# A change to a kernel

A Trainium2 kernel in Tile. Each change is traced through the code before it is run; then its result is given, and at the end why.

## The inputs

From the reference program:

~~~python
D_MODEL = 1024
BATCH = 1
SEQ = 512
DEPTH = 2
CHUNK = 64
RMS_EPS = 1e-6
DN_WIDTH = D_MODEL // 2
DN_DHEAD = 128
DN_HEADS = DN_WIDTH // DN_DHEAD
DN_CONV = 4
SA_WIDTH = D_MODEL // 4
SA_DHEAD = 64
SA_HEADS = SA_WIDTH // SA_DHEAD
SA_DKV = SA_DHEAD
IDX_HEADS = 4
IDX_DHEAD = 64
IDX_TOPK_MAX = 256
Q_BLOCK = 128
HG_WIDTH = D_MODEL // 4
HG_DHEAD = 64
HG_HEADS = HG_WIDTH // HG_DHEAD
D_MIX = DN_WIDTH + SA_WIDTH + HG_WIDTH
D_FF = 2816
FFN_CONV = 3
SPLIT_SIZES = (DN_WIDTH, DN_WIDTH, DN_WIDTH, DN_WIDTH, DN_HEADS, DN_HEADS,
               SA_WIDTH, SA_DKV, SA_DKV, IDX_HEADS * IDX_DHEAD, IDX_DHEAD, IDX_HEADS,
               HG_WIDTH, HG_WIDTH, HG_WIDTH, HG_WIDTH)
D_IN = sum(SPLIT_SIZES)
SPLIT_POINTS = tuple(int(p) for p in np.cumsum(SPLIT_SIZES)[:-1])
HEAD_DIM = 64
LRU_WIDTH = D_MODEL // 2
LRU_BLOCKS = LRU_WIDTH // HEAD_DIM
SB_HEADS = D_MODEL // 256
FOX_HEADS = D_MODEL // 256
SB_WIDTH = SB_HEADS * HEAD_DIM
CONV_WIDTH = 4
LRU_C = 8.0
def setup_inputs(seed=0):
    out = dict(first_inputs(seed))
    for name, value in second_inputs(seed + 1).items():
        if name != "x":
            out[name + "_2"] = value
    return out
def setup_inputs(seed=0):
    import zlib
    import numpy as np
    out = dict(_drawn_inputs(seed))
    spreads = {}
    factors = {'hg_lb': 7.337,
     'hg_norm': 2.996,
     'b_fgate_2': 34.216,
     'conv_b_2': 2.889,
     'b_rgate_2': 57.214,
     'b_igate_2': 32.888,
     'g_qk_2': 3.513}
    for name, (base, spread) in spreads.items():
        noise = np.random.default_rng([zlib.crc32(name.encode()), seed]).standard_normal(out[name].shape)
        drawn = base * np.exp(spread * noise) if base else spread * noise
        out[name] = __import__('jax').numpy.asarray(drawn.astype(out[name].dtype))
    for name, factor in factors.items():
        out[name] = (out[name] * factor).astype(out[name].dtype)
    return out
~~~

## The kernel

This version passes the check below. Parts that the changes do not touch are left out, as marked.

~~~python
from contextlib import ExitStack, contextmanager
import numpy as np
import concourse.bass as bass
import concourse.tile as tile
from concourse import mybir
F32 = mybir.dt.float32
F32R = mybir.dt.float32r
I32 = mybir.dt.int32
AF = mybir.ActivationFunctionType
ALU = mybir.AluOpType
AX = mybir.AxisListType
PSUM = bass.MemoryType.PSUM
MUL, ADD, SUB, MAX, MIN = ALU.mult, ALU.add, ALU.subtract, ALU.max, ALU.min
# ... lines 14 to 16 left out
NEG = -1.0e30
EPS = 1.0e-6
WBLK = 8
ALL = slice(0, 512)
HALVES = (slice(0, 256), slice(256, 512))
# ... lines 22 to 37 left out
TOKC = 332
NT2 = 16
FX0 = 12
TOKC2 = 516
def constants():
    p = np.arange(128)[:, None]
    ph = p % 64
# ... lines 45 to 57 stand in the diff
    c2.append(np.concatenate([one(np.broadcast_to(p == h, (128, 128))) for h in range(4)], 1))
    return np.eye(128, dtype=np.float32), np.concatenate(c1, 1), np.concatenate(c2, 1)
_ID, _K1, _K2 = constants()
WPRI = 100000
TOPC, HGC = 2.4, 0.34
FXC, SBC = 2.97, 0.28
CLK2 = {"F": 7.0, "S": 32.0, "U": 93.0}
# ... lines 65 to 73 left out
M1B = dict(mm=2, dn=3, sc=1, cx=2)
SCB = ("sc", "sc")
DOB = "sc"
TOPO = (1, 2, 3)
ATB = ("dn", "dn", "cx")
HFF = ([(f"g{d}", 1) for d in range(8)], [(f"g{d}", 1, 1) for d in range(8, 12)])
CLK = {"A": 10.94, "B": 55.01, "C": 60.87, "G": 117.0, "D": 49.46}
def build(tc, a, out, layers=(0, 1), blocks=(1, 2), parts=None, dbg=None):
    nc = tc.nc
    V, A, PE, G = nc.vector, nc.scalar, nc.tensor, nc.gpsimd
    es = ExitStack()
    ent = es.enter_context
    pers = ent(tc.tile_pool(name="pers", bufs=1))
    wp = ent(tc.tile_pool(name="wp", bufs=2))
# ... lines 88 to 91 left out
    psum = ent(tc.tile_pool(name="psum", bufs=1, space=PSUM, reuse_waits="tile"))
    drp = ent(tc.tile_pool(name="drp", bufs=1, space=bass.MemoryType.DRAM))
    def tt(o, x, y, op):
        return V.tensor_tensor(o, x, y, op=op)
    def ts(o, x, s1, op0, s2=None, op1=None):
        if op1 is None:
            return V.tensor_scalar(o, x, s1, None, op0=op0)
        return V.tensor_scalar(o, x, s1, s2, op0=op0, op1=op1)
    def stt(o, x, s, y, op0, op1):
        return V.scalar_tensor_tensor(o, x, s, y, op0=op0, op1=op1)
    def act(o, x, f, **kw):
        return A.activation(o, x, f, **kw)
    def mm(o, l, r, start=True, stop=True, **kw):
        return PE.matmul(o, l, r, start=start, stop=stop, **kw)
    def bc(x, n):
        return x.unsqueeze(len(x.shape)).to_broadcast([*x.shape, n])
    def dump(name, ap):
        if dbg is not None and name in dbg:
# ... lines 110 to 119 left out
        return psum.tile([128, 512], F32, tag=f"b{b}", name=name)
    def pst(tag="cx", name="ps"):
        turn = state["banks"][tag]
        turn.append(turn.pop(0))
        return bank(turn[-1], name)
# ... lines 125 to 135 left out
    ident = pers.tile([128, 128], F32, name="ident")
    ones = pers.tile([128, 1], F32, name="ones")
# ... lines 138 to 150 left out
    def c1(l, n, i=0, w=1):
# ... lines 152 to 154 left out
    def split_w(src, shape_n, tiles=None, ahead=WPRI):
        with tc.high_priority(offset=WPRI):
            st = wp.tile([128, WBLK * 128], F32, name="wst", bufs=3)
            nc.sync.dma_start(st[:, :shape_n].rearrange("p (k c) -> p k c", k=src.shape[1]), src)
        with tc.high_priority(offset=ahead):
            hi, lo = tiles or [wp.tile([128, WBLK * 128], F32R, name=n, bufs=2) for n in ("whi", "wlo")]
# ... lines 161 to 164 left out
    def lin(ps, blocks_, xs, order=None):
        n = sum(kt for _, kt, _ in blocks_)
        i = 0
        for k0, kt, src in blocks_:
            hi, lo = src if isinstance(src, tuple) else split_w(src, kt * 128)
# ... lines 170 to 177 left out
    def lin_tok(pss, src, c0, c1_, width, xs):
        n = c1_ - c0
        kb = (WBLK * 128) // n
        for k0 in range(0, KD, kb):
            kt = min(kb, KD - k0)
            hi, lo = split_w(src[:, k0:k0 + kt, c0:c1_], kt * n)
# ... lines 184 to 203 left out
        def slot(self, c=ALL):
# ... lines 205 to 212 left out
            self.q = self.pool.tile([128, 512], F32, tag=tag2, name="sq", bufs=bufs2)
# ... lines 214 to 217 left out
        def cols(self, ps, col, c=ALL):
# ... lines 219 to 230 left out
    def row_of(r, t, c=ALL):
        pr = pst(name="psr")
# ... lines 233 to 255 left out
    def make_h(nxt, d, x, row, pool, tags, c=ALL):
        hl = new_h(d)
        hi, lo, x, row = hl[0][:, c], hl[1][:, c], x[:, c], row[:, c]
# ... lines 259 to 276 left out
    def leave1(pool, l, full, tail, mgs, xs, tags, hts, nxt):
# ... lines 278 to 309 left out
        def update(i):
            c = HALVES[i]
            for d in range(KD):
                G.tensor_tensor(mgs[d][:, c], mgs[d][:, c], rbrow[:, c], op=MUL)
                tt(xs[d][:, c], xs[d][:, c], mgs[d][:, c], ADD)
                if nxt is None:
                    nc.sync.dma_start(out[:, d, c], xs[d][:, c])
                else:
                    make_h(nxt, d, xs[d], row, pool, hts[0], c)
                yield 1.0
        overlap(range(KD - nt, KD), part, take, rows, update, nxt, heads(pool, hts[1]))
        return xs, [new_h(d) for d in range(KD)], row
    class Mixed:
# ... lines 323 to 333 left out
        def finish(self, xs, nxt, hws):
# ... lines 335 to 338 left out
            def update(i):
                c = HALVES[i]
                row_of(rstd(self.yy.cols(pst(name="psn"), 0, c)), rbrow, c)
                yield 2.0
                for d in range(KD):
                    (V if d % 2 else G).tensor_tensor(mgs[i][d], mgs[i][d], rbrow[:, c], op=MUL)
                    tt(xs[d][:, c], xs[d][:, c], mgs[i][d], ADD)
                    if nxt is None:
                        nc.sync.dma_start(out[:, d, c], xs[d][:, c])
                    else:
                        make_h(nxt, d, xs[d], row, pool, (), c)
                    yield 1.0
# ... lines 351 to 369 left out
    def overlap(ds, part, take, rows, update, nxt, hws, early=False, lag=ROWC, half=0):
# ... lines 371 to 384 left out
    def heads(pool, tags):
        tiles = [None] * (4 - sum(n for _, _, n in tags) // 2)
        each = [t[:, i] for tag, bufs, n in tags
                for t in [pool.tile([128, n, WBLK * 128], F32R, tag=tag, name="hw", bufs=bufs)] for i in range(n)]
        return tiles + [each[i:i + 2] for i in range(0, len(each), 2)]
# ... lines 390 to 418 left out
    class Leave2:
# ... lines 420 to 436 left out
        def update(self, i):
            for d in range(KD if self.nxt else 0):
                make_h(self.nxt, d, self.xs[d], self.row, self.pool, self.hts[0], HALVES[i])
                yield 1.0
# ... lines 441 to 444 left out
        held = {}
# ... lines 446 to 451 left out
        held, pss = {}, {}
# ... lines 453 to 467 left out
    def ffn1(l, xs, hs, rb, nxt):
        with phase(f"f1_{l}", mm=6, cx=2) as R:
# ... lines 470 to 472 left out
            for j in range(NF):
# ... lines 474 to 476 left out
                for nt, ps in up_pair(wu, j, hs):
# ... lines 478 to 480 left out
                    act(c, u, AF.Copy, scale=c1(l, "fconv", 3 * nt + 2))
                    stt(c[:, 1:], u[:, :511], c1(l, "fconv", 3 * nt + 1), c[:, 1:], MUL, ADD)
                    stt(c[:, 2:], u[:, :510], c1(l, "fconv", 3 * nt), c[:, 2:], MUL, ADD)
                    y.append(c)
# ... lines 485 to 488 left out
                gs.append((g[:, 0], g[:, 1]))
# ... lines 490 to 495 left out
            tags = [((f"acc{i}", 1), ("sqx", 1) if i == 2 else ("sq", 2)) for i in range(3)]
            return leave1(R, l, down, (2, halves(lambda d: blocks_down(wd, d), gs, held3())), mgs, xs,
                          tags, HFF, nxt)
    def held3(pool=None):
        pairs = [[H[d + i].rearrange("p a t -> p (a t)") for i in range(2)] for d in range(0, KD, 2)]
        if pool is not None:
            pairs[:2] = heads(pool, [("hw0", 1, 2), ("hw1", 1, 2)])[2:]
        return pairs[:3], (None, None, pairs[3])
    def up_pair(w, j, hs):
        for i, nt in enumerate((j, NF + j)):
            yield nt, lin(pbig(), blocks_up(w, nt), hs) if j > 1 else state["head"][2 * j + i]
    def mix1(l, xs, hs, rb, nxt):
        with phase(f"m1_{l}", **M1B) as R:
            return mix1_in(l, xs, hs, nxt, R)
    def mix1_in(l, xs, hs, nxt, R):
        KC = R.tile([128, _K1.shape[1]], F32, name="k1c", bufs=1)
        with tc.high_priority(offset=WPRI):
# ... lines 513 to 521 stand in the diff
            return m.unsqueeze(1).to_broadcast([128, n, 64])
        if state["x"] == "sbuf":
            xd = drp.tile([128, KD, 512], F32, name=f"xd{l}")
            for d in range(KD):
                nc.sync.dma_start(xd[:, d], xs[d])
        else:
            xd = a["xT"]
        wt = a["w1t"][l]
        def proj(nt):
            return lin(pst("mm", "psl"), blocks_up(wt, nt), hs)
        N1 = R.tile([128, 4, TOKC], F32, name="n1", bufs=1)
        def tokens():
            pss = [pst(t, "pst") for t in ("mm", "mm", "cx", "dn")]
            lin_tok(pss, a["w1n"][l], 0, TOKC, TOKC, hs)
            for j in range(4):
                act(N1[:, j], pss[j][:, :TOKC], AF.Copy)
        om = [None] * 8
        def out_tile(k):
            if om[k] is None:
# ... lines 541 to 543 left out
        def dsa_index():
            qi = [R.tile([128, 512], F32, name=f"qi{t}", bufs=1) for t in range(2)]
            for q, ps in zip(qi, state["head"]):
                act(q, ps, AF.Copy)
            kk = R.tile([128, 512], F32, name="kk", bufs=1)
            act(kk, state["head"][2], AF.Copy)
            ks = R.tile([128, 512], F32, name="ks", bufs=1)
            nc.gpsimd.dma_start(ks[0:64], kk[64:128])
            nc.gpsimd.dma_start(ks[64:128], kk[0:64])
            sa.update(qi=qi, k=(kk, ks), ki=(ks, kk))
        def dsa_scores():
            wis = R.tile([128, 4, 4], F32, name="wis", bufs=1)
            ts(wis, N1[:, :, 328:332], 0.0625, MUL)
            for blk in TOPO:
                n = 128 * (blk + 1)
                w = R.tile([128, n], F32, name=f"sc{blk}", bufs=1)
                for h in range(4):
                    hf = slice(64 * (h % 2), 64 * (h % 2) + 64)
                    ps = pst()
                    mm(ps[:, :n], sa["qi"][h // 2][hf, blk * 128:blk * 128 + 128], sa["ki"][h % 2][hf, :n])
                    r = R.tile([128, 512], F32, name="dt", bufs=2)
                    act(r[:, :n], ps[:, :n], AF.Relu)
                    wi = wis[:, blk, h:h + 1]
                    if h == 0:
                        ts(w, r[:, :n], wi, MUL)
# ... lines 569 to 574 left out
        def dsa_top():
            for blk in TOPO:
# ... lines 577 to 582 left out
                ts(w, w, -2.5e38, ALU.is_gt, NEG, MUL)
                sa["b", blk] = w
        def dsa_q():
            sa["q"] = []
            for t in range(2):
                q = R.tile([128, 512], F32, tag=f"qi{t}", name=f"bq{t}", bufs=1)
                act(q, proj(BQ0 + t), AF.Copy, scale=0.125)
                sa["q"].append(q)
                yield 5.2
        def dsa_attend(t, blk):
            n = 128 * (blk + 1)
            q0 = slice(blk * 128, blk * 128 + 128)
            po = pst(ATB[2], name="pso")
            for hh in range(2):
                hf = slice(64 * hh, 64 * hh + 64)
                ps = pst(ATB[0])
                mm(ps[:, :n], sa["q"][t][hf, q0], sa["k"][hh][hf, :n])
                p = softmax(R, ps, n, sa["b", blk][:, :n])
                yield FBC * (1.6 + 0.6 * blk)
                pt = transpose_blocks(R, p, blk + 1, ATB[1])
                yield 1.0 + 0.2 * blk
                for kb in range(blk + 1):
                    mm(po[hf, :128], N1[:, kb, 256:320], pt[:, kb * 128:kb * 128 + 128], start=kb == 0,
                       stop=kb == blk)
                yield 0.2 + 0.2 * blk
            act(sa["q"][t][:, q0], po[:, :128], AF.Copy)
        dn = {}
        def dn_gates():
# ... lines 611 to 613 left out
            tt(z, N1[:, :, 324:328], c1(l, "dtb", 0, 4).unsqueeze(1).to_broadcast([128, 4, 4]), ADD)
            e = s16("de")
            act(e, z, AF.Abs)
            act(e, e, AF.Exp, scale=-1.0)
            act(e, e, AF.Ln, bias=1.0)
            stt(z, z, 0.0, e, MAX, ADD)
            ea = s16("dea")
            act(ea[:, 0], c1(l, "alog", 0, 4), AF.Exp)
            g = s16("dg")
            tt(g, z, ea[:, 0].unsqueeze(1).to_broadcast([128, 4, 4]), MUL)
            ts(g, g, -1.0, MUL)
            be = s16("dbe")
            act(be, N1[:, :, 320:324], AF.Tanh, scale=0.5)
            ts(be, be, 0.5, MUL, 0.5, ADD)
            bh = s16("dbh")
# ... lines 629 to 643 stand in the diff
            w = lambda t: c1(l, "dconv", (h * 3 + i) * 4 + t)
            y = R.tile([128, 512], F32, name="dy", bufs=2)
            act(y, ps, AF.Copy, scale=w(3))
            for t in range(3):
                s_ = 3 - t
# ... lines 649 to 735 stand in the diff
            for lv in range(1, 6):
# ... lines 737 to 805 stand in the diff
            act(sqv, src, AF.Square)
            v = sm.tile([128, 8], F32, name="v8")
            V.tensor_reduce(v[:, :n], sqv, axis=AX.X, op=ADD)
            ts(v[:, :n], v[:, :n], 1.0 / w, MUL, eps_, ADD)
            tt(O, src, bc(rsqrt(v[:, :n], n), w), MUL)
        def dn_out(p, j, O, r):
            for hh in range(2):
                act(O[:, hh], O[:, hh], AF.Copy, scale=r[:, 4 * (j % 2) + 2 * p + hh:4 * (j % 2) + 2 * p + hh + 1])
            po = pst(DOB)
            for hh in range(2):
# ... lines 816 to 824 stand in the diff
                split(out_tile(h), of32[:, hh], slice(j * 128, j * 128 + 128))
        def gate_tile(nt, dst):
            ps = proj(nt)
            y = R.tile([128, 512], F32, name="du", bufs=2)
            act(y, ps, AF.Tanh, scale=0.5)
            stt(dst, y, 1.0, ps, ADD, MUL)
        hg = {}
        def hg_in():
# ... lines 833 to 835 left out
            else:
                e = R.tile([128, 2, 2], F32, name="hle", bufs=1)
                raw = c1(l, "lb", 0, 4).rearrange("p (l t) -> p l t", t=2)
                tt(lb[:, 2:4], raw[:, 0], raw[:, 1], MAX)
                tt(e, raw, lb[:, 2:4].unsqueeze(1).to_broadcast([128, 2, 2]), SUB)
                act(e, e, AF.Exp)
                tt(lb[:, 0:2], e[:, 0], e[:, 1], ADD)
                V.reciprocal(lb[:, 0:2], lb[:, 0:2])
                tt(lb[:, 0:2], lb[:, 0:2], e[:, 1], MUL)
            ts(lb[:, 2:4], lb[:, 0:2], -1.0, MUL, 1.0, ADD)
            sc = R.tile([128, 512], F32, tag="R2", name="hsc", bufs=1)
# ... lines 847 to 854 stand in the diff
                th = R.tile([128, 512], F32, tag="du", name="th", bufs=2)
                act(th, ps, AF.Tanh, scale=0.5)
                stt(q, th, 1.0, ps, ADD, MUL)
                hg["q", t] = q
                yield 5.2
            for t in range(2):
                act(f[:, t], proj(CF0 + t), AF.Sigmoid)
                yield 5.2
            for t in range(2):
                ts(f[:, t], f[:, t], lb[:, 2 + t:3 + t], MUL, lb[:, t:t + 1], ADD)
                k = ks[:, t]
                ts(k, f[:, t], -1.0, MUL, 1.0, ADD)
# ... lines 867 to 872 left out
        def hg_intra(t):
            q, k, B = hg["q", t], hg["k", t], hg["B", t]
            At = R.tile([128, 8, 64], F32, tag="t1", name="hA", bufs=2)
            V.memset(At, 0.0)
            hg["A", t] = At
            for lv in range(6, -1, -1):
                if lv < 6:
                    h = 1 << lv
                    d = R.tile([128, 512], F32, tag="dy", name="hd", bufs=2)
                    v = lambda x: x.rearrange("p (n e c) -> p n e c", e=2, c=h)
                    Bv, dv = v(B), v(d)
                    ref = bc(Bv[:, :, 0, h - 1], h)
                    tt(dv[:, :, 0], ref, Bv[:, :, 0], SUB)
                    tt(dv[:, :, 1], Bv[:, :, 1], ref, SUB)
                    act(d, d, AF.Exp)
                    tt(dv[:, :, 0], dv[:, :, 0], v(k)[:, :, 0], MUL)
                    tt(dv[:, :, 1], dv[:, :, 1], v(q)[:, :, 1], MUL)
                    L, Rr, mask = d, d, kc[f"l{lv}"]
                else:
                    L, Rr, mask = k, q, kc["id"]
                for hh in range(2):
                    ps = pst()
                    kf = slice(64 * hh, 64 * hh + 64)
                    for n in range(8):
                        j, par = divmod(n, 2)
                        c = slice(n * 64, n * 64 + 64)
                        mm(ps[64 * par:64 * par + 64, j * 64:j * 64 + 64], L[kf, c], Rr[kf, c])
                    V.copy_predicated(At[:, 4 * hh:4 * hh + 4], rep8(mask, 4).bitcast(I32),
                                      ps[:, :256].rearrange("p (m c) -> p m c", c=64))
                yield HGC
        def hg_state(t):
# ... lines 904 to 906 left out
            d = R.tile([128, 512], F32, tag="dy", name="hd", bufs=2)
# ... lines 908 to 912 left out
            e = R.tile([128, 512], F32, tag="dy", name="hqd", bufs=2)
# ... lines 914 to 918 left out
            kdn = R.tile([128, 4, 128], F32, tag="R2", name="hkd", bufs=1)
            act(kdn.rearrange("p j k -> p (j k)"), pt, AF.Copy)
            pk = [pst(), pst()]
            for n in range(7):
                j, par = divmod(n, 2)
# ... lines 924 to 929 left out
            for n in range(1, 7):
                j, par = divmod(n, 2)
# ... lines 932 to 934 left out
        def hg_out(t, gs):
            po = pst(name="pho")
            At, Ss, e = hg["A", t], hg["S", t], hg["qd", t]
            for n in range(8):
                j, par = divmod(n, 2)
# ... lines 940 to 943 left out
            O = R.tile([128, 512], F32, tag="dy", name="hO", bufs=2)
            act(O, po, AF.Copy)
            Ov = O.rearrange("p (j h v) -> p j h v", h=2, v=64)
            for hh in range(2):
                kf = slice(64 * hh, 64 * hh + 64)
                pq = pst()
                for n in range(1, 8):
                    j, par = divmod(n, 2)
                    mm(pq[64 * par:64 * par + 64, j * 64:j * 64 + 64], e[kf, n * 64:n * 64 + 64], Ss[kf, n])
                pv = pq[:, :256].rearrange("p (j v) -> p j v", v=64)
                tt(Ov[0:64, 1:, hh], Ov[0:64, 1:, hh], pv[0:64, 1:], ADD)
                tt(Ov[64:128, :, hh], Ov[64:128, :, hh], pv[64:128], ADD)
            head_rms(O.rearrange("p (h d) -> p h d", d=64), O.rearrange("p (h d) -> p h d", d=64), 8, 64, 4 * EPS)
            pt = pst()
            for j in range(4):
                PE.transpose(pt[:, j * 128:j * 128 + 128], O[:, j * 128:j * 128 + 128], ident)
            stt(gs, pt, hg["gn"], gs, MUL, MUL)
            dump(f"oc{t}", gs)
        gn = R.tile([128, 2], F32, name="gn", bufs=1)
        ts(gn, col[1, l][:, C1["dnorm"]:C1["dnorm"] + 2], 0.5, MUL)
        dn["gn"], hg["gn"] = gn[:, 0:1], gn[:, 1:2]
        dn["z"] = False
        dn["v"] = R.tile([128, 16], F32, name="ov", bufs=1)
        zs = {}
# ... lines 968 to 973 left out
        def outputs():
            while not dn["z"]:
                yield 1.0
            for j in range(4):
                if j % 2 == 0:
                    while not {("O", 0, j + 1), ("O", 1, j + 1)} <= set(dn):
                        yield 1.0
                    v = sm.tile([128, 8], F32, name="ov")
                    ts(v, dn["v"][:, 4 * j:4 * j + 8], 1.0 / 128, MUL, EPS, ADD)
                    r = rsqrt(v, 8)
                for p in range(2):
                    dn_out(p, j, dn["O", p, j], r)
                    yield 2.0
                if j == 1:
                    done.add("delta")
        def gates():
            yield from dsa_q()
            for t in range(2):
                gs = R.tile([128, 512], F32, name="hgs", bufs=2)
                gate_tile(CG0 + t, gs)
# ... lines 994 to 1008 stand in the diff
                yield from hg_intra(t)
                yield from hg_state(t)
                hg_out(t, hg["gs", t])
                yield 5.0
            while not dn["z"]:
                yield 1.0
# ... lines 1015 to 1021 stand in the diff
            return lin((pst("mm", "psl") if state["mixer"] else pbig())[:, c], wo(d, c),
                       [(hi[:, c], lo[:, c]) for hi, lo in om])
        mixed = Mixed(R, l, mgs, part, [(("P", 1), ("dsq", 2)), (("R2", 1), ("dsq", 2)), (("t1", 2), ("dt", 2))])
        def first_half():
            while not {"delta", "sparse0", "sparse1", "hgrn"} <= done:
                yield 0.5
            yield from mixed.products(0)
# ... lines 1029 to 1031 left out
        def sparse(t):
            while len(sa.get("q", ())) < 2 or ("U", 1) not in dn:
                yield 0.5
            yield ATC * t
            for blk in range(4):
                while ("b", blk) not in sa:
                    yield 0.5
                yield from dsa_attend(t, blk)
                if blk % 2:
                    while not dn["z"]:
                        yield 1.0
                    c = HALVES[blk // 2]
                    split(out_tile(4 + t), sa["q"][t][:, c], c)
                    done.add(f"sparse{t}")
        state["mixer"] = True
        dsa_index()
        tokens()
        dn_gates()
        weave((CLK["A"], delta(0)), (CLK["B"], delta(1)), (CLK["C"], recurrence()), (CLK["G"], gates()), (CLK["D"], scores()), (0.0, sparse(0)), (0.0, sparse(1)),
              (0.0, outputs()), (0.0, first_half()))
        state["mixer"] = False
        for c in HALVES:
# ... lines 1054 to 1061 stand in the diff
        mx = sm.tile([128, 4], F32, name="mx")
        V.tensor_tensor_reduce(lg, ps[:, :n], bias, 1.0, -3.0e38, ADD, MAX, mx[:, 0:1])
        ts(mx[:, 1:2], mx[:, 0:1], -1.0, MUL)
        state["exp"] = act(lg, lg, AF.Exp, bias=mx[:, 1:2], accum_out=mx[:, 2:3])
        V.reciprocal(mx[:, 3:4], mx[:, 2:3])
        ts(lg, lg, mx[:, 3:4], MUL)
        return lg
    def transpose_blocks(R, p, nb, tag="cx"):
        pt = pst(tag)
        for kb in range(nb):
            PE.transpose(pt[:, kb * 128:kb * 128 + 128], p[:, kb * 128:kb * 128 + 128], ident)
        t = R.tile([128, 512], F32, name="pT", bufs=2)
        act(t[:, :nb * 128], pt[:, :nb * 128], AF.Copy)
        return t
    mods = {}
    def ada_row(pool):
        t = pool.tile([128, D], F32, name="crow", bufs=1)
        if "c" not in state:
            nc.sync.dma_start(t, a["c"].to_broadcast([128, D]))
# ... lines 1081 to 1086 left out
    def ada_step(l, n, row):
        if (l, "raw") not in mods:
            mods[l, "raw"] = pers.tile([128, 72], F32, name=f"mod{l}")
        st = wp.tile([128, WBLK * 128], F32, name="wst", bufs=3)
        nc.sync.dma_start(st, a["w_ada"][l, n])
        V.scalar_tensor_tensor(st, st, 1.0, row, op0=MUL, op1=MUL, accum_out=mods[l, "raw"][:, n:n + 1])
    ended = set()
    def ada_end(l, j):
        ended.add((l, j))
        m = mods[l, "raw"]
        r = slice(24 * j, 24 * j + 24)
        tt(m[:, r], m[:, r], c2(l, "bada", 24 * j, 24), ADD)
        sc, gt = m[:, 24 * j + 8:24 * j + 16], m[:, 24 * j + 16:24 * j + 24]
        stt(sc, sc, 1.0, c2(l, "gnorm", 8 * j, 8), ADD, MUL)
        f = 1.0 if j == 1 else 0.5
        ts(gt, gt, f, MUL, f, ADD)
# ... lines 1103 to 1151 left out
    def mix2_in(l, xs, hs, nxt, R):
        KC = R.tile([128, _K2.shape[1]], F32, name="k2c", bufs=1)
        with tc.high_priority(offset=WPRI):
            nc.sync.dma_start(KC, a["k2"])
        o = 0
        kc = {}
# ... lines 1158 to 1181 left out
        def attend(p, nb, hh, po, v0, q0):
            hf = slice(64 * hh, 64 * hh + 64)
# ... lines 1184 to 1189 left out
        def fox_in():
            pq = pst()
# ... lines 1192 to 1194 left out
            for i in range(4):
                ps = state["head"][i]
                tag, bufs = (("nsq", 2), ("nsq", 2), ("nacc", 1), ("pT", 2))[i]
                sq = R.tile([128, 512], F32, tag=tag, name="nsq", bufs=bufs)
# ... lines 1199 to 1207 left out
            for i in range(4):
                e = R.tile([128, 8, 64], F32, name="fe", bufs=2)
                V.tensor_copy(e, bc(r[:, 8 * i:8 * i + 8], 64))
                pr = pst()
# ... lines 1212 to 1217 left out
        def fox_gates():
# ... lines 1219 to 1231 left out
            one = R.tile([4, 512], F32, name="f1", bufs=1)
# ... lines 1233 to 1235 left out
            pn = pst()
# ... lines 1237 to 1247 left out
        def fox_attend(h):
            t, hh = divmod(h, 2)
            hf = slice(64 * hh, 64 * hh + 64)
# ... lines 1251 to 1253 left out
            po = fx["po", t]
# ... lines 1255 to 1278 left out
        def sb_attend(h, i):
            t, hh = divmod(h, 2)
            hf = slice(64 * hh, 64 * hh + 64)
            if hh == 0 and i == 0:
                sb["po", t] = pst("po", "pso")
            po = sb["po", t]
            for blk in (2 * i, 2 * i + 1):
# ... lines 1286 to 1289 left out
                be = R.tile([128, 512], F32, name="sbe", bufs=2)
# ... lines 1291 to 1294 left out
                E = R.tile([128, 512], F32, name="sbE", bufs=2)
# ... lines 1296 to 1318 left out
        def lru_in(t):
# ... lines 1320 to 1329 left out
            pr = pst("tp")
# ... lines 1331 to 1368 left out
        def stats(grp, tag, c=ALL):
            sq = [R.tile([128, 512], F32, tag=t, name="nsq", bufs=b)[:, c] for t, b in (("nacc", 1), ("nsq", 2))]
            acc = None
            for n, k in enumerate(grp):
                if n > 1:
                    sq[1] = R.tile([128, 512], F32, tag="nsq", name="nsq", bufs=2)[:, c]
# ... lines 1375 to 1456 left out
        def first_half():
            yield from wait("half")
# ... lines 1459 to 1473 left out
    def start(nxt):
        with phase("start", mm=2, cx=6) as R:
# ... lines 1476 to 1501 left out
            def update(i):
                for d in range(KD):
                    make_h(nxt, d, xs[d], row, R, [("ht", 4)], HALVES[i])
                    yield 1.0
# ... lines 1506 to 1508 left out
    st = start(parts[0])
    for p, nxt in zip(parts, list(parts[1:]) + [None]):
        st = {"m1": mix1, "f1": ffn1, "f2": ffn2, "m2": mix2}[p[0]](*p[1:], *st, nxt)
    es.close()
def pack(i):
# ... lines 1514 to 1532 left out
    t1, n1 = [], []
# ... lines 1534 to 1556 left out
    for l in range(2):
# ... lines 1558 to 1560 left out
        gn = i["g_norm_2"][l].reshape(3, 8, 128).transpose(2, 0, 1).reshape(128, 24)
# ... lines 1562 to 1590 left out
~~~

## The check

Each version is built for the chip and then run in the instruction-level simulator with its race detector on. The run must end, and the outputs must be finite and agree with the reference within bounds. A version can fail by a data race, a semaphore race, a deadlock, NaN or inf, wrong values, a read of memory that it has not written, or a refusal by the build. The simulator fills memory that was never written with NaN and refuses most reads of bytes that still belong to an earlier tile. Tile gives a tile its slot at its first write; tiles of one tag take their slots in the order in which the code first writes them, while other ready work may be reordered; a deadlock over slots is found when the kernel is built.

## Change 1, to the kernel above

~~~diff
--- before.py
+++ after.py
@@ -45,13 +45,10 @@
     f = np.arange(128)[None, :]
     f64 = np.arange(64)[None, :]
     one = lambda m: m.astype(np.float32)
-    same = (p // 64) == (f // 64)
-    c1 = [one(same), one(same & (p <= f)), one(same & (p > f)), one(ph <= f64), one(ph == f64),
-          np.where(f64 >= ph, 0.0, NEG).astype(np.float32)]
+    c1 = [one(p <= f), one(p > f), np.where(f >= p, 0.0, NEG).astype(np.float32), one(ph == f64)]
     for b in (1, 2, 4, 8, 16, 32):
         c1.append(one((ph // (2 * b) == f64 // (2 * b)) & (ph % (2 * b) < b) & (f64 % (2 * b) >= b)))
     c1.append(np.where((p < 64) & (f >= 64), NEG, 0.0).astype(np.float32))
-    c1.append(np.concatenate([one(p < 64), one(p >= 64)], 1))
     zero = np.zeros((128, 384), np.float32)
     c2 = [np.where(f > p, NEG, 0.0).astype(np.float32), one(f < p), zero, one(f >= p),
           np.concatenate([one(p < 64), one(p >= 64)], 1)]
@@ -513,9 +510,8 @@
             nc.sync.dma_start(KC, a["k1"])
         o = 0
         kc = {}
-        for n, w in (("same", 128), ("upto", 128), ("after", 128), ("tri", 64), ("id", 64), ("cbias", 64),
-                     ("l0", 64), ("l1", 64), ("l2", 64), ("l3", 64), ("l4", 64), ("l5", 64), ("first", 128),
-                     ("half", 2)):
+        for n, w in (("upto", 128), ("after", 128), ("cbias", 128), ("id", 64), ("l0", 64), ("l1", 64), ("l2", 64),
+                     ("l3", 64), ("l4", 64), ("l5", 64), ("first", 128)):
             kc[n] = KC[:, o:o + w]
             o += w
         def rep8(m, n=8):
@@ -629,15 +625,14 @@
             ts(bh, be, 0.5, MUL)
             ps = pst()
             gf = g.rearrange("p j h -> p (j h)")
-            ls = (kc["upto"], kc["after"], kc["half"][:, 0:1].to_broadcast([128, 128]),
-                  kc["half"][:, 1:2].to_broadcast([128, 128]))
+            ls = (kc["upto"], kc["after"], ones.to_broadcast([128, 128]))
             for i, m in enumerate(ls):
                 mm(ps[:, 16 * i:16 * i + 16], m, gf)
             G = s16("dG")
             V.tensor_copy(G.rearrange("p j h -> p (j h)"), ps[:, :16])
-            E = R.tile([128, 4, 4, 4], F32, name="dE", bufs=1)
-            act(E.rearrange("p a j h -> p (a j h)"), ps[:, :64], AF.Exp)
-            dn.update(g=g, be=be, bh=bh, G=G, E=E)
+            E = R.tile([128, 3, 4, 4], F32, name="dE", bufs=1)
+            act(E.rearrange("p a j h -> p (a j h)"), ps[:, :48], AF.Exp)
+            dn.update(be=be, bh=bh, G=G, E=E)
         def dn_conv(h, i, dst):
             nt = DN0 + 3 * h + i
             ps = state["head"][3] if nt == DN0 else proj(nt)
@@ -649,87 +644,85 @@
                 stt(y[:, s_:], ps[:, :512 - s_], w(t), y[:, s_:], MUL, ADD)
             u = R.tile([128, 512], F32, name="du", bufs=2)
             act(u, y, AF.Tanh, scale=0.5)
-            stt(dst, u.rearrange("p (n c) -> p n c", c=64), 1.0, y.rearrange("p (n c) -> p n c", c=64), ADD, MUL)
-        kqE = [None] * 4
-        MQ = [None] * 2
+            stt(dst, u, 1.0, y, ADD, MUL)
+        KQ, CC, MQ, UF, TB = {}, {}, {}, {}, {}
+        def blk(j):
+            return slice(j * 128, j * 128 + 128)
         def dn_head(h):
-            KQ = R.tile([128, 2, 8, 64], F32, name="KQ", bufs=2)
-            VT = R.tile([128, 8, 64], F32, tag="dsq", name="VT", bufs=2)
-            for i, dst in ((0, KQ[:, 1]), (1, KQ[:, 0]), (2, VT)):
+            p, hh = divmod(h, 2)
+            kq = KQ[h] = R.tile([128, 2, 512], F32, name=f"KQ{h}", bufs=1)
+            VT = R.tile([128, 512], F32, tag="dsq", name="VT", bufs=2)
+            for i, dst in ((0, kq[:, 1]), (1, kq[:, 0]), (2, VT)):
                 dn_conv(h, i, dst)
                 yield 5.2
-            g, be, bh, G, E = dn["g"], dn["be"], dn["bh"], dn["G"], dn["E"]
+            be, bh, G, E = dn["be"], dn["bh"], dn["G"], dn["E"]
             v8 = sm.tile([128, 8], F32, name="v8")
             for i in range(2):
                 pn = pst("dn")
                 for j in range(4):
-                    PE.transpose(pn[:, j * 128:j * 128 + 128],
-                                 KQ[:, 1 - i, 2 * j:2 * j + 2].rearrange("p n c -> p (n c)"), ident)
+                    PE.transpose(pn[:, blk(j)], kq[:, 1 - i, blk(j)], ident)
                     sq = R.tile([128, 128], F32, name="osq", bufs=2)
-                    act(sq, pn[:, j * 128:j * 128 + 128], AF.Square, accum_out=v8[:, 4 * i + j:4 * i + j + 1])
+                    act(sq, pn[:, blk(j)], AF.Square, accum_out=v8[:, 4 * i + j:4 * i + j + 1])
             ts(v8, v8, 4.0e-6, ADD)
             ri = rsqrt(v8, 8)
-            CC = R.tile([128, 6, 4], F32, name="CC", bufs=2)
+            cc = CC[h] = R.tile([128, 5, 4], F32, name=f"CC{h}", bufs=1)
             rk = ri[:, 4:8]
-            ts(CC[:, 5], ri[:, 0:4], 128.0 ** -0.5, MUL)
-            tt(CC[:, 0], CC[:, 5], E[:, 0, :, h], MUL)
-            tt(CC[:, 4], rk, be[:, :, h], MUL)
-            tt(CC[:, 1], CC[:, 4], E[:, 0, :, h], MUL)
-            tt(CC[:, 2], rk, E[:, 1, :, h], MUL)
-            V.tensor_copy(CC[:, 3], rk)
+            ts(cc[:, 4], ri[:, 0:4], 128.0 ** -0.5, MUL)
+            tt(cc[:, 0], cc[:, 4], E[:, 0, :, h], MUL)
+            tt(cc[:, 3], rk, be[:, :, h], MUL)
+            stt(cc[:, 1], cc[:, 3], -1.0, E[:, 0, :, h], MUL, MUL)
+            tt(cc[:, 2], rk, E[:, 1, :, h], MUL)
             kd = X[:, h].rearrange("p (j k) -> p j k", k=128)
             for j in range(4):
-                act(kd[:, j], pn[:, j * 128:j * 128 + 128], AF.Copy, scale=CC[:, 2, j:j + 1])
-            R1 = R.tile([128, 4, 64], F32, tag="dr", name="R1", bufs=2)
-            tt(R1, rep8(kc["tri"], 4), bc(g[:, :, h], 64), MUL)
+                act(kd[:, j], pn[:, blk(j)], AF.Copy, scale=cc[:, 2, j:j + 1])
             pg = pst("dn")
-            mm(pg[:, :256], kc["same"], R1.rearrange("p j c -> p (j c)"))
-            dS = R.tile([128, 4, 64], F32, name="dS", bufs=2)
-            tt(dS, pg[:, :256].rearrange("p (j c) -> p j c", c=64), bc(G[:, :, h], 64), SUB)
-            tt(dS, dS, rep8(kc["cbias"], 4), ADD)
+            for j in range(4):
+                PE.transpose(pg[:, blk(j)], G[:, j, h:h + 1].to_broadcast([128, 128]), ident)
+            dS = R.tile([128, 4, 128], F32, name="dS", bufs=1)
+            tt(dS, pg.rearrange("p (j c) -> p j c", c=128), bc(G[:, :, h], 128), SUB)
+            tt(dS, dS, kc["cbias"].unsqueeze(1).to_broadcast([128, 4, 128]), ADD)
             act(dS, dS, AF.Exp)
-            tt(dS, dS, bc(CC[:, 3], 64), MUL)
+            tt(dS, dS, bc(rk, 128), MUL)
             yield 2.0
-            R2 = R.tile([128, 8, 64], F32, name="R2", bufs=1)
-            tt(R2, rep8(kc["id"]), bc(CC[:, 4:6].rearrange("p a j -> p (a j)"), 64), MUL)
+            pk = pst("dn")
+            for j in range(4):
+                mm(pk[:, blk(j)], kq[:, 0, blk(j)], kq[:, 0, blk(j)])
+            t1 = R.tile([128, 4, 128], F32, name="t1", bufs=2)
+            tt(t1, pk.rearrange("p (j c) -> p j c", c=128), dS, MUL)
             pr = pst("dn")
-            mm(pr, kc["same"], R2.rearrange("p j c -> p (j c)"))
-            pk = pst("dn")
-            for n in range(8):
-                j, par = divmod(n, 2)
-                mm(pk[64 * par:64 * par + 64, j * 128:j * 128 + 128], KQ[:, 0, n], KQ[:, :, n])
-            t1 = R.tile([128, 4, 2, 64], F32, name="t1", bufs=2)
-            pkv = pk.rearrange("p (j a c) -> p j a c", a=2, c=64)
-            prv = pr.rearrange("p (a j c) -> p a j c", a=2, c=64)
-            if MQ[h // 2] is None:
-                MQ[h // 2] = R.tile([128, 2, 2, 4, 64], F32, name=f"MQ{h // 2}", bufs=1)
-            for i in range(2):
-                tt(t1[:, :, i], pkv[:, :, i], dS, MUL)
-                tt(MQ[h // 2][:, i, h % 2], t1[:, :, i], prv[:, i], MUL)
+            for j in range(4):
+                PE.transpose(pr[:, blk(j)], cc[:, 3, j:j + 1].to_broadcast([128, 128]), ident)
+            prv = pr.rearrange("p (j c) -> p j c", c=128)
+            if hh == 0:
+                MQ[p] = R.tile([128, 2, 4, 128], F32, name=f"MQ{p}", bufs=1)
+                UF[p] = R.tile([128, 8, 128], F32, name=f"UF{p}", bufs=1)
+                TB[p] = R.tile([128, 2, 8, 64], F32, name="TNb", bufs=1)
+            m = slice(4 * hh, 4 * hh + 4)
+            for of in (0, 64):
+                hf = slice(of, of + 64)
+                tt(TB[p][hf, 0, m], t1[hf, :, hf], prv[hf, :, hf], MUL)
+            tt(UF[p][0:64, m, 64:128], t1[0:64, :, 64:128], prv[0:64, :, 64:128], MUL)
+            pq = pst("dn")
+            for j in range(4):
+                mm(pq[:, blk(j)], kq[:, 0, blk(j)], kq[:, 1, blk(j)])
+            tt(MQ[p][:, hh], pq.rearrange("p (j c) -> p j c", c=128), dS, MUL)
             yield 2.0
             pv = pst("dn")
             for j in range(4):
-                PE.transpose(pv[:, j * 128:j * 128 + 128], VT[:, 2 * j:2 * j + 2].rearrange("p n c -> p (n c)"), ident)
+                PE.transpose(pv[:, blk(j)], VT[:, blk(j)], ident)
             vb = X[:, 4 + h].rearrange("p (j k) -> p j k", k=128)
             for j in range(4):
-                act(vb[:, j], pv[:, j * 128:j * 128 + 128], AF.Copy, scale=bh[:, j, h:h + 1])
+                act(vb[:, j], pv[:, blk(j)], AF.Copy, scale=bh[:, j, h:h + 1])
             dn["kd", h], dn["vb", h] = kd, vb
-            kqE[h] = R.tile([128, 4, 4, 64], F32, name=f"kqE{h}", bufs=1)
-            for i in range(2):
-                pw = pst("dn")
-                for j in range(4):
-                    PE.transpose(pw[:, j * 128:j * 128 + 128], CC[:, i, j:j + 1].to_broadcast([128, 128]), ident)
-                dst = kqE[h][:, :, 1:3] if i == 0 else kqE[h][:, :, 0:4:3]
-                tt(dst, KQ[:, 1 - i].rearrange("p (j e) c -> p j e c", e=2),
-                   pw.rearrange("p (j e c) -> p j e c", e=2, c=64), MUL)
-                yield 1.0
+            yield 1.0
         def dn_inverse(p):
-            MT = MQ[p][:, 0].rearrange("p h j c -> p (h j) c")
+            MT, U = TB[p][:, 0], TB[p][:, 1]
             def flat(x):
                 return x.rearrange("p m c -> p (m c)")
-            TN = R.tile([128, 2, 8, 64], F32, name=f"TN{p}", bufs=1)
+            TN = R.tile([128, 2, 8, 64], F32, name="TNa", bufs=1)
             T, N = TN[:, 0], TN[:, 1]
-            U = R.tile([128, 8, 64], F32, name=f"U{p}", bufs=1)
+            lo, up = slice(0, 64), slice(64, 128)
+            G.memset(UF[p][up, :, lo], 0.0)
             tt(U, MT, rep8(kc["l0"]), MUL)
             stt(U, U, -1.0, rep8(kc["id"]), MUL, ADD)
             V.transpose(flat(T), flat(U))
@@ -737,69 +730,84 @@
                 tt(N, MT, rep8(kc[f"l{lv}"]), MUL)
                 ps = pst("dn")
                 for m in range(8):
-                    for hf in (slice(0, 64), slice(64, 128)):
+                    for hf in (lo, up):
                         mm(ps[hf, m * 64:m * 64 + 64], N[hf, m], T[hf, m])
                 P = R.tile([128, 8, 64], F32, name="P", bufs=1)
                 act(flat(P), ps, AF.Copy)
                 ps = pst("dn")
                 for m in range(8):
-                    for hf in (slice(0, 64), slice(64, 128)):
+                    for hf in (lo, up):
                         mm(ps[hf, m * 64:m * 64 + 64], P[hf, m], U[hf, m])
                 tt(U, U, ps.rearrange("p (m c) -> p m c", c=64), SUB)
                 if lv < 5:
                     V.transpose(flat(T), flat(U))
                 yield 4.5
-            dn["U", p] = U
+            V.transpose(flat(T)[lo], flat(U)[lo])
+            V.tensor_copy(T[32:64, :, 0:32], T[0:32, :, 32:64])
+            V.memset(T[0:32, :, 32:64], 0.0)
+            for hf in (lo, up):
+                act(UF[p][hf, :, hf], U[hf], AF.Copy)
+            ps = pst("dn")
+            for m in range(8):
+                mm(ps[up, m * 64:m * 64 + 64], UF[p][lo, m, up], T[lo, m])
+            P = R.tile([128, 8, 64], F32, name="P", bufs=1)
+            act(flat(P)[up], ps[up], AF.Copy)
+            ps = pst("dn")
+            for m in range(8):
+                mm(ps[lo, m * 64:m * 64 + 64], P[up, m], U[up, m])
+            act(UF[p][lo, :, up], ps[lo].rearrange("p (m c) -> p m c", c=64), AF.Copy, scale=-1.0)
+            yield 4.5
+            dn["U", p] = UF[p]
         def dn_scan(p):
             st = None
-            for n in range(8):
-                j, par = divmod(n, 2)
-                hf, of = slice(64 * par, 64 * par + 64), slice(64 - 64 * par, 128 - 64 * par)
-                if n == 0:
+            hs = (2 * p, 2 * p + 1)
+            for j in range(4):
+                if j == 0:
                     O = R.tile([128, 2, 128], F32, name=f"dO{p}", bufs=1)
-                elif par == 0:
+                else:
                     O = X[:, 4 + 2 * p:6 + 2 * p, (j - 1) * 128:j * 128]
-                r = R.tile([128, 2, 128], F32, tag=f"dr{p}", name="dr", bufs=1)
                 u = R.tile([128, 2, 128], F32, tag=f"dU{p}", name="dU", bufs=1)
                 pa = pst(SCB[p], "pa")
+                pu, po = ([pa[:, i + hh * 128:i + hh * 128 + 128] for hh in range(2)] for i in (0, 256))
+                r = [dn["vb", h][:, j] for h in hs]
+                if j:
+                    for i, o in ((0, pu), (1, po)):
+                        for hh, h in enumerate(hs):
+                            mm(o[hh], KQ[h][:, i, blk(j)], st[:, hh])
+                    rt = R.tile([128, 2, 128], F32, tag="dr", name="dr", bufs=1)
+                    for hh, h in enumerate(hs):
+                        stt(rt[:, hh], pu[hh], CC[h][:, 1, j:j + 1], r[hh], MUL, ADD)
+                        r[hh] = rt[:, hh]
+                    for hh, h in enumerate(hs):
+                        act(O[:, hh], po[hh], AF.Copy, scale=CC[h][:, 0, j:j + 1])
                 for hh in range(2):
-                    h = 2 * p + hh
-                    vb = dn["vb", h][hf, j]
-                    if n:
-                        mm(pa[:, hh * 128:hh * 128 + 128],
-                           kqE[h][:, j, 2 * par:2 * par + 2].rearrange("p a c -> p (a c)"), st[:, hh],
-                           start=hh == 0, stop=False, skip_group_check=True)
-                        tt(r[hf, hh], vb, pa[hf, hh * 128:hh * 128 + 128], SUB)
+                    mm(pu[hh], UF[p][:, hh * 4 + j], r[hh])
+                act(u, pa[:, :256].rearrange("p (h d) -> p h d", d=128), AF.Copy)
+                if j < 3:
+                    for hh, h in enumerate(hs):
+                        mm(pu[hh], dn["kd", h][:, j], u[:, hh])
+                for hh in range(2):
+                    mm(po[hh], MQ[p][:, hh, j], u[:, hh])
+                if j < 3:
+                    s2 = R.tile([128, 2, 128], F32, name=f"dS{p}", bufs=2)
+                    for hh, h in enumerate(hs):
+                        if j:
+                            stt(s2[:, hh], st[:, hh], dn["E"][:, 2, j, h:h + 1], pu[hh], MUL, ADD)
+                        else:
+                            V.tensor_copy(s2[:, hh], pu[hh])
+                    st = s2
+                for hh, h in enumerate(hs):
+                    w = CC[h][:, 4, j:j + 1]
+                    if j:
+                        stt(O[:, hh], po[hh], w, O[:, hh], MUL, ADD)
                     else:
-                        V.tensor_copy(r[hf, hh], vb)
+                        act(O[:, hh], po[hh], AF.Copy, scale=w)
+                yield 4.0
+                dn["O", p, j] = O
                 for hh in range(2):
-                    mm(pa[hf, hh * 128:hh * 128 + 128], dn["U", p][hf, hh * 4 + j], r[hf, hh], start=hh == 0,
-                       stop=False, skip_group_check=True)
-                act(u[hf], pa[hf, :256].rearrange("p (h d) -> p h d", d=128), AF.Copy)
-                for hh in range(2):
-                    h = 2 * p + hh
-                    mm(pa[of, hh * 128:hh * 128 + 128], MQ[p][hf, 1, hh, j], u[hf, hh], start=not n and hh == 0,
-                       stop=False, skip_group_check=True)
-                    if n < 7:
-                        mm(pa[:, 256 + hh * 128:384 + hh * 128], dn["kd", h][hf, j], u[hf, hh], start=False,
-                           stop=False, skip_group_check=True)
-                act(O[of], pa[of, :256].rearrange("p (h d) -> p h d", d=128), AF.Copy)
-                if n < 7:
-                    s2 = R.tile([128, 2, 128], F32, name=f"dS{p}", bufs=2)
-                    up = pa[:, 256:512].rearrange("p (h d) -> p h d", d=128)
-                    if n:
-                        tt(s2, st, bc(dn["E"][:, 2 + par, j, 2 * p:2 * p + 2], 128), MUL)
-                        tt(s2, s2, up, ADD)
-                    else:
-                        V.tensor_copy(s2, up)
-                    st = s2
-                yield 4.0
-                if par:
-                    dn["O", p, j] = O
-                    for hh in range(2):
-                        sq = R.tile([128, 128], F32, name="osq", bufs=2)
-                        c = 8 * (j // 2) + 4 * (j % 2) + 2 * p + hh
-                        act(sq, O[:, hh], AF.Square, accum_out=dn["v"][:, c:c + 1])
+                    sq = R.tile([128, 128], F32, name="osq", bufs=2)
+                    c = 8 * (j // 2) + 4 * (j % 2) + 2 * p + hh
+                    act(sq, O[:, hh], AF.Square, accum_out=dn["v"][:, c:c + 1])
         def head_rms(src, O, n, w, eps_=EPS):
             sq = R.tile([128, 512], F32, name="dsq", bufs=2)
             sqv = sq[:, :n * w].rearrange("p (h d) -> p h d", d=w)
@@ -816,9 +824,7 @@
                 PE.transpose(po[:, hh * 128:hh * 128 + 128], O[:, hh], ident)
             pov = po[:, :256].rearrange("p (h t) -> p h t", t=128)
             of32 = R.tile([128, 2, 128], F32, name="dof", bufs=1)
-            for hf, of in ((0, 64), (64, 0)):
-                stt(of32[:, :, of:of + 64], pov[:, :, hf:hf + 64], dn["gn"],
-                    zs[p][:, :, j * 128 + of:j * 128 + of + 64], MUL, MUL)
+            stt(of32, pov, dn["gn"], zs[p][:, :, blk(j)], MUL, MUL)
             for hh in range(2):
                 h = 2 * p + hh
                 dump(f"oa{h}{j}", of32[:, hh])
@@ -847,8 +853,8 @@
             V.memset(sc, 1.0)
             V.memset(sc[:, 0:512:64], 0.0)
             f = R.tile([128, 2, 512], F32, name="hf", bufs=1)
-            qs = R.tile([128, 2, 512], F32, tag="KQ", name="hq", bufs=2)
-            ks = R.tile([128, 2, 512], F32, tag="KQ", name="hk", bufs=2)
+            qs = R.tile([128, 2, 512], F32, tag="hqk", name="hq", bufs=2)
+            ks = R.tile([128, 2, 512], F32, tag="hqk", name="hk", bufs=2)
             for t in range(2):
                 q = qs[:, t]
                 ps = proj(CQ0 + t)
@@ -994,15 +1000,15 @@
                 hg["gs", t] = gs
                 yield 5.2
             for p in range(2):
-                while ("U", p) not in dn:
+                while ("U", 1) not in dn:
                     yield 1.0
-                zs[p] = R.tile([128, 2, 512], F32, tag=f"TN{p}", name="zs", bufs=1)
+                zs[p] = R.tile([128, 2, 512], F32, tag="TN" + "ab"[p], name="zs", bufs=1)
                 for hh in range(2):
                     gate_tile(AZ0 + 2 * p + hh, zs[p][:, hh])
                     yield 5.2
             dn["z"] = True
         def recurrence():
-            while kqE[3] is None:
+            while ("vb", 3) not in dn:
                 yield 1.0
             yield from hg_in()
             for t in range(2):
@@ -1015,7 +1021,7 @@
             for t in range(2):
                 split(out_tile(6 + t), hg["gs", t])
             done.add("hgrn")
-        mo = [R.tile([128, 4, 256], F32, tag=f"kqE{i}", name=f"mo{i}", bufs=1) for i in range(4)]
+        mo = [R.tile([128, 4, 256], F32, tag=f"KQ{i}", name=f"mo{i}", bufs=1) for i in range(4)]
         mgs = [[mo[2 * i + d // 4][:, d % 4] for d in range(KD)] for i in range(2)]
         wo = twice(a["w_out1"][l])
         def part(d, c):
@@ -1054,8 +1060,8 @@
             for d in (slice(0, 4), slice(4, 8)):
                 nc.sync.dma_start(X[:, d, c], xd[:, d, c])
         state["x"] = "sbuf"
-        hws = heads(R, [(t, b, 1) for t, b in (("MQ0", 1), ("MQ1", 1), ("KQ", 2), ("KQ", 2), ("hf", 1), ("TN0", 1),
-                                               ("TN1", 1), ("n1", 1))])
+        hws = heads(R, [(t, b, 1) for t, b in (("MQ0", 1), ("MQ1", 1), ("hqk", 2), ("hqk", 2), ("hf", 1), ("TNa", 1),
+                                               ("TNb", 1), ("n1", 1))])
         return mixed.finish([X[:, d] for d in range(KD)], nxt, hws)
     def softmax(R, ps, n, bias):
         lg = R.tile([128, 512], F32, name="dt", bufs=2)[:, :n]
~~~

### Trace

1. Hunks in order.
- `constants` and `kc`: 128-wide "upto", "after" and "cbias"; "same", "tri" and "half" go.
- `dn_gates`: three masks, `E` is [128,3,4,4], and `g` leaves `dn`.
- `dn_head`: per-head tags `KQ{h}` and `CC{h}`, 128-token chunks, new `UF{p}`, and `TB[p]` under tag `TNb`, bufs=1. The "dn" banks serve.
- `dn_inverse`: `TN` under tag `TNa`, bufs=1, plus a merge of two 64-blocks.
- `dn_scan`: four chunks, no open accumulation groups.
- `dn_out`: one `stt`.
- `hq`/`hk` move to tag `hqk`, `zs` to `TNa`/`TNb`, `mo` to `KQ{i}`. `hws` follows.

2. Do the constants match? The list writes 128+128+128+64+6·64+128 = 960 columns. The reader takes 3·128, 64, six of 64, and 128, which is 960 in the same order. `_K1.shape[1]` sizes the tile. This agrees.

3. Gates. `ps[:, :48]` is filled by three matmuls of 16 columns. `E[:,0]` is exp of the cumulative sum, `E[:,1]` of the rest, `E[:,2]` of the chunk total. `ones` is a [128,1] tile whose fill is in left-out lines; its name fits. Only `E[:, 0]`, `E[:, 1]` and `E[:, 2]` are read later. No printed line still uses `dn["g"]`.

4. Names. `G = s16("dG")` is local to `dn_gates`, and `dn_head` unpacks its own `G`. `dn_inverse` assigns no `G`, so `G.memset` is the GpSimd engine, on SBUF. `blk` as a loop variable is local to each function that uses it so; `dn_head`, `dn_scan` and `dn_out` see the function.

5. Head arithmetic. The transpose of a broadcast `G[:, j, h:h+1]` gives G of the column token in every row. Subtracting G by partition and adding NEG where f<p gives the upper decay, scaled by `rk`. `MQ` is [128,2,4,128], 4 KiB, written whole for both `hh`. `TB[p][:, 0]` gets both diagonal 64-blocks, and `UF` gets the upper-right block in `[0:64, m, 64:128]`. Each tensor_tensor has at most one PSUM input, as the Trainium skill's "PSUM — Partial Sum Buffer" requires: `t1` is in SBUF, `prv` in PSUM.

6. Inverse merge. `V.transpose` works in 32×32 blocks. For a 64-block this leaves U's upper-right quarter transposed in place. `tensor_copy(T[32:64, :, 0:32], T[0:32, :, 32:64])` moves it down, and the memset clears the source, giving a full transpose on `lo`. The first product is BᵀUaᵀ = (UaB)ᵀ on `up`; the second, with `P[up]` stationary, is UaBUb on `lo`, stored with scale -1. That is the off-diagonal inverse. `UF[up, :, lo]` is zeroed. Every byte of `UF` is written before the scan.

7. Scan. For j=0, `r` is `vb` and the state is copied from `pu`. For j=1, `pu` and `po` hold K·S and Q·S; `cc[:,1]` is negative, so `stt` forms vb minus the prediction; `O` receives Q·S first, then `stt` adds. For j=3 no new state is made. `O` at j=1 overwrites column 0:128 of `vb`, last read at j=0. Each matmul in `pa` is its own complete group, so clearing the bank's bits harms nobody. Arithmetic and initialisation hold.

8. Slots. `TB[0]` and `TB[1]` share the single `TNb` slot. Formerly `TN{p}`, `U{p}` and `MQ{p}` were separate per pair. Can head 2 write `TB[1]` while pair 0's inverse still has work? `weave((CLK["A"], delta(0)), (CLK["B"], delta(1)), ...)` interleaves them with starts 10.94 and 55.01. The bodies of `weave` and `delta` are left out. The printed yields give the likely timing.

9. If each `delta` runs its two heads and then the inverse, one head yields 3·5.2 + 2 + 2 + 1 = 20.6. Pair 0's heads end at 10.94 + 41.2 = 52.14. The five levels are issued at 52.14, 56.64, 61.14, 65.64 and 70.14; the merge is issued at 74.64. Head 2 passes its convolutions at 70.61 and reaches the code after `yield 2.0` at 72.61. There it issues `pk`, `pr`, the allocation of `TB[1]` and its first write. So `TB[1]` is first written in program order between level 5 and the merge of pair 0. The old head length, 21.6, put the end of pair 0's heads at 54.14, just before 55.01, which supports that order for `delta`.

10. Does that merely delay? The merge still reads `U = TB[0][:,1]`: `V.transpose(flat(T)[lo], flat(U)[lo])`, `act(UF[p][hf, :, hf], U[hf], ...)` and `mm(..., P[up, m], U[up, m])`. `TB[0]` is released only after these. Other ready work could overtake the blocked write, so PSUM must be checked.

11. "dn" has three banks, each one tag with bufs=1 and taken in turn. Call them a, b, c. At 72.61: `pk`=a, `pr`=b, `pq`=c. At 74.61: `pv`=a. At 74.64 the merge takes `ps`=b. Bank b is held by `pr`, whose readers are the `tt(TB[p][hf, 0, m], ..., prv...)` writes and the UF write. The `TB[p]` writes await `TB[0]`'s slot, which awaits the merge's last matmul, which awaits `P`, which awaits `ps` in bank b. That is a cycle. If `pv` instead came after the merge, the merge's first `ps` is a and its second is b, and that second product is itself the last reader of `U`. The cycle remains.

12. Could a wait prevent it? No added line makes head 2 wait for `("U", 0)`. The gates were changed to `while ("U", 1) not in dn`, which protects `zs` from both pairs, but nothing printed protects `TB[1]`. `TNa` for pair 1 comes at about 96.2, after 79.14, so that one is safe.

13. Remaining places. `mo` on `KQ{i}` is first written after "delta" and the rest are done. `hqk` is 4 KiB times 2. KQ formerly took 8 KiB plus `kqE` 16; now 16 plus 8. `UF` adds 4 KiB over `U`, while the smaller `dr` tags and narrower constants give back about as much. The recurrence waits on `("vb", 3)`, set in `dn_head`.

14. Weighing. The mathematics closes. The one fault found is the shared `TNb` slot closed through bank b, and its order rests on the unseen `weave` and `delta`. If these follow the printed clocks, the build should find a slot deadlock before anything runs. The forecast is a deadlock, with a pass as the alternative if a hidden wait separates the pairs.

Verdict before the run: it deadlocks (chance of passing: 36 in 100).

### Result

The version deadlocked.

~~~text
DeadlockException: Deadlock detected!
Tile ps_1530 (needed by I-1531, InstMatmult from kernel.py::102) is waiting for a slot of tag 'b4' of pool 'psum' (bufs=1); all of that tag's slots are held by ps_1496.
Tile TNb_1503 (needed by I-1504, InstTensorTensor from kernel.py::92) is waiting for a slot of tag 'TNb' (without tag= or offset=, a tile's tag is its name) of pool 'm1_0' (bufs=1); all of that tag's slots are held by TNb_796.
Tile ps_1847 (needed by I-1848, InstMatmult from kernel.py::102) is waiting for a slot of tag 'b3' of pool 'psum' (bufs=1); all of that tag's slots are held by ps_1783.
Tile hd_2431 (needed by I-2432, InstTensorTensor from kernel.py::92) is waiting for a slot of tag 'dy' of pool 'm1_0' (bufs=2); all of that tag's slots are held by hd_2346, hd_2405.
Tile ps_2352 (needed by I-2353, InstMatmult from kernel.py::102) is waiting for a slot of tag 'b6' of pool 'psum' (bufs=1); all of that tag's slots are held by ps_2326.
Tile ps_2362 (needed by I-2363, InstMatmult from kernel.py::102) is waiting for a slot of tag 'b7' of pool 'psum' (bufs=1); all of that tag's slots are held by ps_2336.
Tile psl_3320 (needed by I-3327, InstMatmult from kernel.py::102) is waiting for a slot of tag 'b1' of pool 'psum' (bufs=1); all of that tag's slots are held by psl_3163.
Tile whi_3575 (needed by I-3577, InstActivation from kernel.py::100) is waiting for a slot of tag 'whi' (without tag= or offset=, a tile's tag is its name) of pool 'wp' (bufs=2); all of that tag's slots are held by whi_3323, whi_3363.
Tile psl_3360 (needed by I-3367, InstMatmult from kernel.py::102) is waiting for a slot of tag 'b0' of pool 'psum' (bufs=1); all of that tag's slots are held by psl_3276.
Tile wst_3730 (needed by I-3731, InstDMACopy from kernel.py::155) is waiting for a slot of tag 'wst' (without tag= or offset=, a tile's tag is its name) of pool 'wp' (bufs=3); all of that tag's slots are held by wst_3573, wst_3632, wst_3681.
[cut]
~~~

## Trying a fix

Step 11 found this: `TNb_1503` is `TB[1]`, `TNb_796` is `TB[0]`, and `ps_1531` likely a merge product on `b4`, held by `pr` (`ps_1496`). The message is cut. The repair can order pair 1's block after pair 0's merge, before `pk` takes a bank; a second slot costs 4 KiB.

~~~diff
--- before.py
+++ after.py
@@ -685,4 +685,6 @@
             tt(dS, dS, bc(rk, 128), MUL)
             yield 2.0
+            while p and ("U", 0) not in dn:
+                yield 1.0
             pk = pst("dn")
             for j in range(4):
~~~

`dn["U", 0]` is set after the last code that reads `TB[0]`, so every write of `TB[1]` now follows it, and head 2 holds no unread bank while it waits. No space is added. Pair 1 moves back by about seven clock units. A hidden dependence in `delta`, or a fault in the scan or in values that the deadlock hid, remains possible; a pass is likelier. Chance of passing: 77 in 100.

The patched version passed the check.

The tile that waits on `b4` is `ps_1530`, not `ps_1531`: 1531 is the number of the matmul that needs it. The pass confirms that ordering pair 1's `TB` after pair 0's merge removes the deadlock, and that the slots and values meet the check; the patched version was not run on a chip. The patch cures the fault. It gives up overlap: heads 2 and 3 issue nothing from `pk` on until `("U", 0)` is set. A slot per pair is another place to mend, untested for space. The forecast's "about seven clock units" rests on the left-out `weave` and `delta`.

## Why change 1 failed

The deciding rule comes from the check's text and the message: a tag with bufs=1 has one slot, given at the first write, and the next tile waits until the last use of the earlier one. Neither that last use nor work that it waits for may need a bank held for the waiting write. Before the change `TN{p}`, `U{p}` and `MQ{p}` had one slot per pair, so head 2's masked products did not wait for pair 0's inverse.

On a chip. The build stops while the instructions are being ordered, so no program exists and nothing reaches a chip.

The trace in hindsight. Steps 8 to 11 decided it, and the message bears out the shared `TNb` slot and the bank cycle. Step 9 rested on the left-out bodies of `weave` and `delta`; the message settles that `pr` came before a blocked matmul in the same bank. Which product `ps_1530` is remains likely only, and step 11's cycle stands for either. The pass of the patched version settles that the space left open in step 13 suffices, and that the arithmetic of steps 5 to 7 meets the check.

To carry over. When tiles of two interleaved generators are merged into one bufs=1 tag, find the last reader of the first tile and check whether the second generator can take another shared slot, here a PSUM bank, and hold it until its blocked first write, while this last reader, or work that it waits for, still needs that slot.
